# Moving the high-half rounding of the six lead-turn weight chunks from the Pool queue to the Activation queue

A Trainium2 kernel in raw Bass, reviewed for correctness before it was run.

## The reference

~~~python
import math
import jax, jax.numpy as jnp
from jax import lax
import numpy as np
D_MODEL = 1024
BATCH = 1
SEQ = 512
DEPTH = 1
N_HEADS_A = D_MODEL // 128
HEAD_DIM_A = 64
A_QK_WIDTH = N_HEADS_A * 2 * HEAD_DIM_A
A_V_WIDTH = N_HEADS_A * 2 * HEAD_DIM_A
N_HEADS_B = D_MODEL // 128
DK_B = 128
DV_B = 128
B_QK_WIDTH = N_HEADS_B * DK_B
B_V_WIDTH = N_HEADS_B * DV_B
CONV_B = 4
CHUNK_B = 64
N_BRANCH = 2
D_FF = ((8 * D_MODEL // 3 + 127) // 128) * 128
CONV_FF = 3
D_PLE = 256
N_BUCKETS = 32
MAX_DISTANCE = 128
Q_BLOCK = 128
EPS = 1e-6
NEG_INF = -1e30
SPLITS = (A_QK_WIDTH, A_QK_WIDTH, A_V_WIDTH, B_QK_WIDTH, B_QK_WIDTH, B_V_WIDTH, B_V_WIDTH, N_HEADS_B, N_HEADS_B, N_BRANCH * D_MODEL)
D_IN = sum(SPLITS)
kernel_name = "hybrid_diffattn_gdn_convffn_block"
def rmsnorm(x, g):
    xf = x.astype(jnp.float32)
    y = xf * lax.rsqrt(jnp.mean(xf * xf, axis=-1, keepdims=True) + EPS)
    return (y * g.astype(jnp.float32)).astype(x.dtype)
def l2norm(x):
    xf = x.astype(jnp.float32)
    return xf * lax.rsqrt(jnp.sum(xf * xf, axis=-1, keepdims=True) + EPS)
def causal_dwconv(x, w):
    K = w.shape[0]
    S = x.shape[1]
    xp = jnp.pad(x, ((0, 0), (K - 1, 0), (0, 0)))
    y = xp[:, 0:S] * w[0]
    for j in range(1, K):
        y = y + xp[:, j:j + S] * w[j]
    return y
def rel_bucket(rel):
    n = jnp.maximum(rel, 0)
    max_exact = N_BUCKETS // 2
    nf = jnp.maximum(n, 1).astype(jnp.float32)
    large = max_exact + (jnp.log(nf / max_exact) / math.log(MAX_DISTANCE / max_exact) * (N_BUCKETS - max_exact)).astype(jnp.int32)
    large = jnp.minimum(large, N_BUCKETS - 1)
    return jnp.where(n < max_exact, n, large)
def diff_attention(q, k, v, lam, bias_table):
    B, S, H, _, d = q.shape
    nb = S // Q_BLOCK
    qb = q.reshape(B, nb, Q_BLOCK, H, 2, d).transpose(1, 0, 2, 3, 4, 5)
    k_pos = jnp.arange(S)
    def block(args):
        idx, q_blk = args
        q_pos = idx * Q_BLOCK + jnp.arange(Q_BLOCK)
        rel = q_pos[:, None] - k_pos[None, :]
        bias = bias_table[rel_bucket(rel)].astype(jnp.float32).transpose(2, 0, 1)
        logits = jnp.einsum('bqhjd,bkhjd->bhjqk', q_blk, k, preferred_element_type=jnp.float32)
        logits = logits + bias[None, :, None]
        logits = jnp.where((rel >= 0)[None, None, None], logits, NEG_INF)
        probs = jax.nn.softmax(logits, axis=-1)
        w = probs[:, :, 0] - lam * probs[:, :, 1]
        return jnp.einsum('bhqk,bkhe->bqhe', w.astype(v.dtype), v)
    out = lax.map(block, (jnp.arange(nb), qb))
    return out.transpose(1, 0, 2, 3, 4).reshape(B, S, H, 2 * d)
def gated_delta_rule(q, k, v, g, beta):
    B, S, H, dk = q.shape
    dv = v.shape[-1]
    C = CHUNK_B
    N = S // C
    def to_chunks(t):
        return t.reshape(B, N, C, H, t.shape[-1]).transpose(1, 0, 3, 2, 4)
    q, k, v = to_chunks(q), to_chunks(k), to_chunks(v)
    g = jnp.cumsum(g.reshape(B, N, C, H).transpose(1, 0, 3, 2), axis=-1)
    beta = beta.reshape(B, N, C, H).transpose(1, 0, 3, 2)
    tril = jnp.tril(jnp.ones((C, C), dtype=bool))
    strict = jnp.tril(jnp.ones((C, C), dtype=bool), -1)
    decay = jnp.exp(jnp.where(tril, g[..., :, None] - g[..., None, :], -jnp.inf))
    k_beta = k * beta[..., None]
    v_beta = v * beta[..., None]
    kkT = jnp.einsum('nbhid,nbhjd->nbhij', k_beta, k)
    A = jnp.eye(C, dtype=jnp.float32) + jnp.where(strict, kkT * decay, 0.0)
    rhs = jnp.concatenate([v_beta, k_beta * jnp.exp(g)[..., None]], axis=-1)
    sol = lax.linalg.triangular_solve(A, rhs, left_side=True, lower=True, unit_diagonal=True)
    u = sol[..., :dv]
    w = sol[..., dv:]
    attn_intra = jnp.where(tril, jnp.einsum('nbhid,nbhjd->nbhij', q, k) * decay, 0.0)
    def step(state, inp):
        q_c, k_c, u_c, w_c, g_c, a_c = inp
        v_new = u_c - w_c @ state
        o = (q_c * jnp.exp(g_c)[..., None]) @ state + a_c @ v_new
        g_last = g_c[..., -1]
        k_dec = k_c * jnp.exp(g_last[..., None] - g_c)[..., None]
        state = state * jnp.exp(g_last)[..., None, None] + jnp.swapaxes(k_dec, -1, -2) @ v_new
        return state, o
    s0 = jnp.zeros((B, H, dk, dv), dtype=jnp.float32)
    _, o = lax.scan(step, s0, (q, k, u, w, g, attn_intra))
    return o.transpose(1, 0, 3, 2, 4).reshape(B, S, H, dv)
def setup_inputs(seed: int = 0) -> dict:
    key = jax.random.key(seed)
    ks = jax.random.split(key, 26)
    f32 = jnp.float32
    nrm = lambda k, shape, s: jax.random.normal(k, shape, f32) * s
    gain = lambda k, shape: 1.0 + 0.02 * jax.random.normal(k, shape, f32)
    dt = jnp.exp(jax.random.uniform(ks[10], (DEPTH, N_HEADS_B), f32, math.log(1e-3), math.log(1e-1)))
    return {
        "x": nrm(ks[0], (BATCH, SEQ, D_MODEL), 1.0),
        "p": nrm(ks[1], (DEPTH, BATCH, SEQ, D_PLE), 1.0),
        "w_in": nrm(ks[2], (DEPTH, D_MODEL, D_IN), D_MODEL ** -0.5),
        "attn_norm": gain(ks[3], (DEPTH, D_MODEL)),
        "qnorm_a": gain(ks[4], (DEPTH, HEAD_DIM_A)),
        "knorm_a": gain(ks[5], (DEPTH, HEAD_DIM_A)),
        "lam_a": nrm(ks[6], (DEPTH, 4, HEAD_DIM_A), 0.1),
        "subln_a": gain(ks[7], (DEPTH, 2 * HEAD_DIM_A)),
        "rel_bias": nrm(ks[8], (N_BUCKETS, N_HEADS_A), 0.3),
        "conv_b": nrm(ks[9], (DEPTH, CONV_B, 2 * B_QK_WIDTH + B_V_WIDTH), CONV_B ** -0.5),
        "a_log_b": jnp.log(jax.random.uniform(ks[11], (DEPTH, N_HEADS_B), f32, 1.0, 16.0)),
        "dt_bias_b": dt + jnp.log(-jnp.expm1(-dt)),
        "onorm_b": gain(ks[12], (DEPTH, DV_B)),
        "w_br_a": nrm(ks[13], (DEPTH, A_V_WIDTH, D_MODEL), A_V_WIDTH ** -0.5),
        "w_br_b": nrm(ks[14], (DEPTH, B_V_WIDTH, D_MODEL), B_V_WIDTH ** -0.5),
        "w_out": nrm(ks[15], (DEPTH, D_MODEL, D_MODEL), D_MODEL ** -0.5),
        "ffn_norm": gain(ks[16], (DEPTH, D_MODEL)),
        "w_up": nrm(ks[17], (DEPTH, D_MODEL, 2 * D_FF), D_MODEL ** -0.5),
        "conv_ff": nrm(ks[18], (DEPTH, CONV_FF, 2 * D_FF), CONV_FF ** -0.5),
        "conv_ff_bias": nrm(ks[19], (DEPTH, 2 * D_FF), 0.01),
        "w_down": nrm(ks[20], (DEPTH, D_FF, D_MODEL), D_FF ** -0.5),
        "ple_norm": gain(ks[21], (DEPTH, D_MODEL)),
        "w_ple_gate": nrm(ks[22], (DEPTH, D_MODEL, D_MODEL), D_MODEL ** -0.5),
        "w_ple_proj": nrm(ks[23], (DEPTH, D_PLE, D_MODEL), D_PLE ** -0.5),
    }
def reference(x, p, w_in, attn_norm, qnorm_a, knorm_a, lam_a, subln_a, rel_bias, conv_b, a_log_b, dt_bias_b, onorm_b, w_br_a, w_br_b, w_out, ffn_norm, w_up, conv_ff, conv_ff_bias, w_down, ple_norm, w_ple_gate, w_ple_proj):
    Bsz, S, _ = x.shape
    cuts = np.cumsum(SPLITS)[:-1].tolist()
    for i in range(DEPTH):
        lam_init = 0.8 - 0.6 * math.exp(-0.3 * i)
        h = rmsnorm(x, attn_norm[i])
        proj = h @ w_in[i]
        qa, ka, va, qb, kb, vb, zb, bb, ab, gl = jnp.split(proj, cuts, axis=-1)
        qa = rmsnorm(qa.reshape(Bsz, S, N_HEADS_A, 2, HEAD_DIM_A), qnorm_a[i]) * (HEAD_DIM_A ** -0.5)
        ka = rmsnorm(ka.reshape(Bsz, S, N_HEADS_A, 2, HEAD_DIM_A), knorm_a[i])
        lq = lam_a[i].astype(jnp.float32)
        lam = jnp.exp(jnp.sum(lq[0] * lq[1])) - jnp.exp(jnp.sum(lq[2] * lq[3])) + lam_init
        oa = diff_attention(qa, ka, va.reshape(Bsz, S, N_HEADS_A, 2 * HEAD_DIM_A), lam, rel_bias)
        oa = (rmsnorm(oa, subln_a[i]) * (1.0 - lam_init)).reshape(Bsz, S, A_V_WIDTH)
        qkv = jax.nn.silu(causal_dwconv(jnp.concatenate([qb, kb, vb], axis=-1), conv_b[i]))
        qb, kb, vb = jnp.split(qkv, [B_QK_WIDTH, 2 * B_QK_WIDTH], axis=-1)
        qb = l2norm(qb.reshape(Bsz, S, N_HEADS_B, DK_B)) * (DK_B ** -0.5)
        kb = l2norm(kb.reshape(Bsz, S, N_HEADS_B, DK_B))
        vb = vb.reshape(Bsz, S, N_HEADS_B, DV_B).astype(jnp.float32)
        beta = jax.nn.sigmoid(bb.astype(jnp.float32))
        g = -jnp.exp(a_log_b[i].astype(jnp.float32)) * jax.nn.softplus(ab.astype(jnp.float32) + dt_bias_b[i].astype(jnp.float32))
        ob = gated_delta_rule(qb, kb, vb, g, beta).astype(x.dtype)
        ob = (rmsnorm(ob, onorm_b[i]) * jax.nn.silu(zb.reshape(Bsz, S, N_HEADS_B, DV_B))).reshape(Bsz, S, B_V_WIDTH)
        gates = jax.nn.sigmoid(gl.reshape(Bsz, S, N_BRANCH, D_MODEL))
        mixed = gates[:, :, 0] * (oa @ w_br_a[i]) + gates[:, :, 1] * (ob @ w_br_b[i])
        x = x + mixed @ w_out[i]
        h = rmsnorm(x, ffn_norm[i])
        u = causal_dwconv(h @ w_up[i], conv_ff[i]) + conv_ff_bias[i]
        ug, uv = jnp.split(u, 2, axis=-1)
        x = x + (jax.nn.silu(ug) * uv) @ w_down[i]
        h = rmsnorm(x, ple_norm[i])
        x = x + jax.nn.sigmoid(h @ w_ple_gate[i]) * (p[i] @ w_ple_proj[i])
    return x
_drawn_inputs = setup_inputs
def setup_inputs(seed=0):
    import zlib
    import numpy as np
    out = dict(_drawn_inputs(seed))
    spreads = {}
    factors = {'attn_norm': 3.555,
     'qnorm_a': 7.974,
     'knorm_a': 6.906,
     'subln_a': 52.531,
     'onorm_b': 42.52,
     'ffn_norm': 12.279,
     'conv_ff_bias': 24.311,
     'ple_norm': 200.0,
     'rel_bias': 4.738,
     'p': 8.0,
     'w_ple_gate': 8.0,
     'w_ple_proj': 8.0}
    for name, (base, spread) in spreads.items():
        noise = np.random.default_rng([zlib.crc32(name.encode()), seed]).standard_normal(out[name].shape)
        drawn = base * np.exp(spread * noise) if base else spread * noise
        out[name] = __import__('jax').numpy.asarray(drawn.astype(out[name].dtype))
    for name, factor in factors.items():
        out[name] = (out[name] * factor).astype(out[name].dtype)
    return out
~~~

## The kernel before

This version passed the check below.

Parts that the change does not touch are left out, as marked.

~~~python
import math
from contextlib import ExitStack
import numpy as np
import concourse.bass as bass
from concourse import mybir
F32 = mybir.dt.float32
F32R = mybir.dt.float32r
ALU = mybir.AluOpType
ACT = mybir.ActivationFunctionType
AX_X = mybir.AxisListType.X
P = 128
T = 512
NT = T // P
D = 1024
KD = D // P
H = 8
HEAD = 64
SUB = 32
ROWS = 4 * H
STEPS = ((2, 3, 1, 3, 5, 1, 3, 5, 1, 4, 5), ((1, 1), (1, 1, 1), (1, 1, 1), (1, 1, 1)))
STEPS_LATE = ((2, 3, 1, 2, 4, 1, 2, 3, 1, 2, 2), ((0, 0), (1, 1, 1), (1, 1, 1), (1, 1, 1)))
STEPS_LAST = ((2, 3, 2, 3, 4, 1, 3, 3, 1, 2, 1), ((1, 1), (2, 2, 2), (2, 2, 2), (2, 2, 2)))
FF = 2816
KF = FF // P
PLE = 256
KP = PLE // P
PIECE = 2
EPS = 1e-6
NEG = -1e30
LAM_INIT = 0.8 - 0.6 * math.exp(0.0)
COLS = {"qa": 0, "ka": D, "va": 2 * D, "qb": 3 * D, "kb": 4 * D, "vb": 5 * D, "zb": 6 * D,
        "ba": 7 * D, "g0": 7 * D + 16, "g1": 8 * D + 16}
C_ID, C_FLIP, C_CUM, C_HALF, C_ONES, C_MASK, C_HOT = 0, 1, 2, 3, 4, 5, 6
CONST_COLS = C_HOT * P + 384
LINE = 384
PA_ATTN, PA_FFN, PA_PLE, PA_CONV, PA_QN, PA_KN, PA_SUB, PA_ON = 0, 8, 16, 24, 120, 121, 122, 123
PA_TAP = (128, 128 + 44, 256)
PA_FBIAS = 256 + 44
# ... lines 39 to 65 left out
class Segment:
    def __init__(self, stream, turns, slots, banks):
        self.first, self.turns, self.slots, self.banks = stream.count, turns, slots, banks
        self.slot0, self.bank0 = dict(stream.slot), dict(stream.bank)
        stream.count += turns * len(slots)
        for s in slots:
            stream.slot[s] = stream.slot.get(s, 0) + turns
        for b in banks:
            stream.bank[b] = stream.bank.get(b, 0) + turns
    def at(self, n, turn=0):
        turn, n = turn + n // len(self.slots), n % len(self.slots)
        s, b = self.slots[n], self.banks[n]
        return Chunk(turn * len(self.slots) + (self.first + n), s,
                     turn * self.slots.count(s) + (self.slot0.get(s, 0) + self.slots[:n].count(s) + 1),
                     b, turn * self.banks.count(b) + (self.bank0.get(b, 0) + self.banks[:n].count(b)))
FIRST = ("qa", "ka", "va")
TURN = ("qb", "vb", "qa", "ka", "va", "zb")
LATE = ("qb", "vb", "zb")
KEY_BANKS = (5, 6, 7)
HEAD_BANKS = (1, 0, 2)
AHEAD = {"qa": 2, "ka": 2, "va": 2, "qb": 1, "vb": 1, "zb": 1}
class Stream:
    def __init__(self):
# ... lines 89 to 93 left out
        self.keys = heads(H)
        self.first = heads(len(FIRST))
        self.lead = heads(len(TURN))
        self.heads = [heads(len(TURN)) for _ in range(H - 2)]
        self.late = heads(len(LATE))
        slots, four = [(self.count + i) % 4 for i in range(4)], [0, 1, 2, 3]
        self.mix_a = Segment(self, KD // 2, slots, [2, 1, 3, 0])
# ... lines 101 to 110 left out
FFN_PARTS = (8, 8, 6)
FFN_FIRST = (0, 8, 16)
FFN_ORDER = (("up", 0), ("up", 1), ("down", 0), ("up", 2), ("down", 1), ("down", 2))
FFN_HALF = (0, 1, 0)
def build(nc, x, p, w_in, attn_norm, qnorm_a, knorm_a, lam_a, subln_a, rel_bias, conv_b, a_log_b,
# ... lines 116 to 119 left out
    with ctx:
        def sb(name, shape, dt=F32, stack=ctx):
            return stack.enter_context(nc.sbuf_tensor(name, shape, dt))
        sems = {}
        def sem(name):
            if name not in sems:
                sems[name] = ctx.enter_context(nc.semaphore(name))
# ... lines 127 to 138 left out
        LOW, UP = slice(0, HEAD), slice(HEAD, P)
# ... lines 140 to 175 left out
        first.close()
        lead = ExitStack()
        dd = sb("dd", [P, ROWS, HEAD], F32, lead)
        xs = sb("xs", [P, SUB, SUB], F32, lead)
        li = sb("li", [P, SUB, SUB], F32, lead)
        prod = sb("prod", [P, 256], F32, lead)
        lt6 = sb("lt6", [P, ROWS, HEAD], F32, lead)
        lead.close()
        lead = ExitStack()
        sb("dd_again", [P, ROWS, HEAD], F32, lead)
        dec2 = sb("dec2", [P, NT, P], F32, lead)
        crow2 = sb("crow2", [P, NT, P], F32, lead)
        lead.close()
        lead = ExitStack()
        zb, sqo = (sb(n, [P, T], F32, lead) for n in ("zb", "sqo"))
        qeg, at_, vbt, kdec = (sb(n, [P, NT, P], F32, lead) for n in ("qeg", "at_", "vbt", "kdec"))
        state = sb("state", [P, P], F32, lead)
        lead.close()
        sb("lead_room", [P, 25 * 256], F32, ws)
        silu = [sb(f"silu{n}", [P, T], F32, ws) for n in range(2)]
# ... lines 196 to 225 left out
        bank = [ctx.enter_context(nc.psum_tensor(f"bank{b}", [P, T], F32)) for b in range(8)]
# ... lines 227 to 233 left out
        dram_rows = nc.dram_tensor("cum_rows_out", (NT * H, P), F32, kind="Internal").ap()
        dram_line = nc.dram_tensor("bias_line", (H, LINE), F32, kind="Internal").ap()
# ... lines 236 to 253 left out
        IN_BANKS = (3, 4, 5, 1, 2, 7)
        @block.sync
        def _(sp):
            def load(c, w, col0, k=KD, row0=0):
                if not isinstance(c.number, int):
                    split = sp.to_reg(c.number - 3)
                    sp.wait_ge(sem("consts_in"), 16)
                    sp.wait_ge(low_ready, split)
                elif c.number > 3:
                    sp.wait_ge(low_ready, c.number - 3)
# ... lines 264 to 303 left out
            for n in range(5, H):
                load(stream.keys.at(n), w_in0, COLS["kb"] + n * P)
                key_rows(n - 3)
            for n, name in enumerate(FIRST):
                load(stream.first.at(n), w_in0, COLS[name])
                key_rows(n + 5)
            for n, name in enumerate(TURN):
                load(stream.lead.at(n), w_in0, COLS[name] + (AHEAD[name] - 1) * P)
                if n == 0:
                    rows_of(0)
            for h in range(H - 2):
                for n, name in enumerate(TURN):
                    if n == 2:
                        rows_of(h + 1)
                    load(stream.heads[h].at(n), w_in0, h * P + (COLS[name] + AHEAD[name] * P))
            for n, name in enumerate(LATE):
                if n == 1:
                    rows_of(H - 1)
                load(stream.late.at(n), w_in0, COLS[name] + (H - 2 + AHEAD[name]) * P)
            for seg, gate, branch in ((stream.mix_a, COLS["g0"], bra0), (stream.mix_b, COLS["g1"], brb0)):
                with sp.Fori(0, KD // 2) as n:
                    for q in range(2):
                        load(seg.at(q, n), w_in0, n * (2 * P) + (gate + q * P))
                    for q in range(2):
                        load(seg.at(2 + q, n), branch, n * (2 * P) + q * P)
            sp.wait_ge(sem("ob_done"), H + 1)
            for t in range(NT):
                sp.dma_start(x_back[:, t, :], x[0, t * P:(t + 1) * P, :]).then_inc(sem("x_back_in"), 16)
            with sp.Fori(0, KD // 4) as n:
                for q in range(4):
                    load(stream.out.at(q, n), wout0, n * (4 * P) + q * P)
            for name, part in FFN_ORDER:
                if name == "up":
                    with sp.Fori(0, FFN_PARTS[part] // 2) as n:
                        for q in range(4):
                            first = (FFN_FIRST[part] + q // 2) * P + (q % 2) * FF
                            load(stream.up[part].at(q, n), w_up0, n * (2 * P) + first)
                    if part == 0:
                        sp.wait_ge(product_ready, stream.up[0].first)
                        sp.dma_start(p_tok[:, :, :], p[0, 0].rearrange("(t q) c -> q t c", q=P)).then_inc(sem("p_in"), 16)
                else:
                    with sp.Fori(0, KD // 4) as n:
                        for q in range(4):
                            load(stream.down[part].at(q, n), w_down0, n * (4 * P) + q * P,
                                 FFN_PARTS[part], FFN_FIRST[part] * P)
            with sp.Fori(0, KD // 2) as n:
                for q in range(4):
                    c = stream.ple.at(q, n)
                    if q % 2 == 0:
                        load(c, gate0, n * (2 * P) + (q // 2) * P)
                    else:
                        load(c, proj0, n * (2 * P) + (q // 2) * P, KP)
            with sp.Fori(0, KD) as n:
                sp.wait_ge(sem("y_ready"), n + 1)
                sp.dma_start(out[0, :, bass.ds(n * P, P)].rearrange("(t p) c -> p t c", p=P),
                             y_tok[:, :, bass.ds(n * P, P)]).then_inc(sem("stored"), 16)
            sp.wait_ge(sem("stored"), 16 * KD)
        @block.gpsimd
        def _(pool):
            def split(c, k=KD):
                pool.wait_ge(high_ready, c.number + 1)
                for k0 in range(0, k, PIECE):
                    ks = slice(k0, min(k0 + PIECE, k))
                    ins = pool.tensor_tensor(wlo[c.slot][:, ks, :], raw[c.slot][:, ks, :],
                                             whi[c.slot][:, ks, :].bitcast(F32), ALU.subtract)
                ins.then_inc(low_ready, 1)
            def both(c):
                if isinstance(c.number, int):
                    come, multiplied = c.arrival * 16, c.number - 3
                else:
                    come, multiplied = pool.to_reg(c.arrival * 16), pool.to_reg(c.number - 3)
                    pool.wait_ge(sem("consts_in"), 16)
                pool.wait_ge(arrived[c.slot], come)
                if not isinstance(multiplied, int) or multiplied > 0:
                    pool.wait_ge(product_ready, multiplied)
                pool.tensor_copy(whi[c.slot][:, :, :], raw[c.slot][:, :, :]).then_inc(high_ready, 1)
                split(c)
            pool.memset(o_a[:, 1:H + 1, :], 0.0).then_inc(sem("xf_set"), 1)
            for c in [stream.ba.at(0)] + [stream.keys.at(n) for n in range(H)]:
                both(c)
            for c in [stream.first.at(n) for n in range(len(FIRST))] + [stream.lead.at(n) for n in range(len(TURN))]:
                both(c)
            for h in range(H - 2):
                for n in range(len(TURN)):
                    both(stream.heads[h].at(n))
                    if h == 0 and n == 0:
                        pool.wait_ge(sem("turned_back"), 2)
                        pool.wait_ge(low_ready, stream.heads[0].at(0).number + 1)
                        for b in range(2):
                            pool.tensor_copy(xf[strip(b), :, strip(b)], li[strip(b), :, :]).then_inc(sem("xf_set"), 1)
                            pool.wait_ge(sem("xf_set"), b + 2)
            for n in range(len(LATE)):
                both(stream.late.at(n))
            for n in range(13):
                both(stream.mix_a.at(n))
            for n in range(13, 16):
                split(stream.mix_a.at(n))
            segments = [(stream.mix_b, [KD] * 4), (stream.out, [KD] * 4)]
            for name, part in FFN_ORDER:
                if name == "up":
                    segments.append((stream.up[part], [KD] * 4))
                else:
                    segments.append((stream.down[part], [FFN_PARTS[part]] * 4))
            segments.append((stream.ple, [KD, KP] * 2))
            for seg, ks in segments:
                with pool.Fori(0, seg.turns) as n:
                    for q in range(4):
                        split(seg.at(q, n), ks[q])
        @block.tensor
        def _(pe):
            for name in ("a_turned", "a_scores"):
                pe.sem_inc(sem(name), 1)
            def gemm(c, x_hi, x_lo, k=KD, x0=0, more=None, ready=None):
                pe.wait_ge(low_ready, c.number + 1)
                if not isinstance(c.uses, int) or c.uses > 0:
                    pe.wait_ge(bank_free[c.bank], c.uses)
                acc = bank[c.bank][:, :]
                for i in range(k):
                    if ready is not None:
                        pe.wait_ge(sem(ready[0]), ready[1] + i + 1)
                    for n, (w, xx) in enumerate(((whi, x_hi), (whi, x_lo), (wlo, x_hi))):
                        last = i == k - 1 and n == 2
                        mm = pe.matmul(acc, w[c.slot][:, i, :], xx[:, x0 + i, :],
                                       start=(i == 0 and n == 0), stop=last)
                    if i < k - 1:
                        yield
                if more is not None:
                    mm = more(acc)
                mm.then_inc(product_ready, 1)
                yield
            def run(*gens):
                for g in gens:
                    for _ in g:
                        pass
            class Fill:
                def __init__(self, *gens):
                    self.gens = list(gens)
                def step(self, n=1):
                    for _ in range(n):
                        while self.gens:
                            try:
                                next(self.gens[0])
                                break
                            except StopIteration:
                                self.gens.pop(0)
                def rest(self):
                    while self.gens:
                        self.step()
            pe.wait_ge(sem("consts_in"), 16)
            for t in range(NT):
                if t == NT - 1:
                    pe.wait_ge(sem("params_in"), 16 * 13)
                    pe.transpose(bank[0][:, 0:124], prow[0:124, 0, :], ident[0:124, 0:124])
                    pe.transpose(bank[0][:, P:P + 88], prow[0:88, 1, :], ident[0:88, 0:88])
                    pe.transpose(bank[0][:, 2 * P:2 * P + 88], prow[0:88, 2, :],
                                 ident[0:88, 0:88]).then_inc(sem("params_T"), 1)
                pe.wait_ge(sem("x_normed"), t + 1)
                for c in range(len(IN_BANKS)):
                    mm = pe.transpose(bank[IN_BANKS[c]][:, t * P:(t + 1) * P], x_tok[:, t, c * P:(c + 1) * P], ident)
                    if t == NT - 1:
# ... lines 464 to 466 left out
            pe.matmul(bank[6][0:H, 0:LINE], tab[:, :], hot[:, :], start=True, stop=True).then_inc(sem("line_mm"), 1)
            for c in range(len(IN_BANKS), KD):
                pe.wait_ge(sem("h_split"), c - len(IN_BANKS) + 1)
                for t in range(NT):
                    mm = pe.transpose(bank[IN_BANKS[c % len(IN_BANKS)]][:, t * P:(t + 1) * P], x_tok[:, t, c * P:(c + 1) * P], ident)
                mm.then_inc(sem("x_T"), 1)
            run(gemm(stream.ba.at(0), hn_hi, hn_lo, ready=("h_split", 0)))
            f = Fill(*[gemm(stream.keys.at(n), hn_hi, hn_lo) for n in range(H)],
                     *[gemm(stream.first.at(n), hn_hi, hn_lo) for n in range(len(FIRST))])
            f.step(2)
            pe.wait_ge(sem("ba_gates"), 1)
# ... lines 478 to 567 left out
            HALF = ROWS // 2
# ... lines 569 to 743 left out
            def fill_of(seg, names, h=0):
                return [gemm(seg.at(n, h), hn_hi, hn_lo) for n in range(len(names))]
            def place(seg, names, h=0):
                return lambda name: seg.at(names.index(name), h)
            lead_turn(place(stream.lead, TURN), fill_of(stream.lead, TURN))
            for h in range(H - 2):
                turn(h, place(stream.heads[h], TURN), fill_of(stream.heads[h], TURN))
            turn(H - 2, place(stream.late, LATE), fill_of(stream.late, LATE) + [gemm(stream.mix_a.at(0, 0), hn_hi, hn_lo)],
                 more_a=False, steps=STEPS_LATE)
# ... lines 753 to 834 left out
        def _(act):
# ... lines 836 to 843 left out
            def rsqrt(dst, src, scale, name, value):
                link(nc.scalar.activation(dst, src, ACT.Ln, bias=sm[:, 28:29], scale=scale))
                done(nc.scalar.activation(dst, dst, ACT.Exp, scale=-0.5), name, value)
            def high(c):
                act.wait_ge(arrived[c.slot], c.arrival * 16)
                if not isinstance(c.number, int) or c.number > 3:
# ... lines 850 to 875 left out
            for c in range(KD):
                act.wait_ge(sem("x_T"), c + 1)
                done(nc.scalar.activation(hn_hi[:, c, :], bank[IN_BANKS[c % len(IN_BANKS)]][:, :], ACT.Copy,
                                          scale=pt[:, PA_ATTN + c:PA_ATTN + c + 1]), "h_high", c + 1)
            def prep_qk(h, n, c):
# ... lines 881 to 952 left out
                if h > 0:
                    act.wait_ge(sem("zb_ready"), h)
                done(nc.scalar.activation(s, bank[c.bank][:, :], ACT.Exp, scale=-1.0), bank_free[c.bank], c.uses + 1)
                sigmoid(s, "z_sigmoid", h + 1)
            def square_q(h):
                act.wait_ge(sem("q_silu"), h + 1)
                if h > 1:
                    act.wait_ge(sem("ob_mixed"), h - 1)
                link(nc.scalar.activation(sqb[h % 2][:, :], qb[:, :], ACT.Square))
            def k_copy(h):
                act.wait_ge(sem("kb_T"), h + 1)
                if h > 0:
                    act.wait_ge(sem("kb_read"), h)
                done(nc.scalar.activation(kT[:, :, :], tiles(6), ACT.Copy), "k_copied", h + 1)
            def key_norms():
                act.wait_ge(sem("k_sums"), 1)
                link(nc.scalar.activation(kln[:, :], ksum[:, :], ACT.Ln, bias=sm[:, 28:29]))
                link(nc.scalar.activation(kroot[:, :], kln[:, :], ACT.Exp, scale=0.5))
                done(nc.scalar.activation(kz[:, :], kln[:, :], ACT.Exp, scale=-1.0), "k_root", 1)
            def ob_r(h):
                act.wait_ge(sem("ob_sum"), h + 1)
                done(nc.scalar.activation(sqo[:, :], bank[5][:, :], ACT.Ln, bias=sm[:, 30:31], scale=1.0 / P),
                     "ob_sum_read", h + 1)
                done(nc.scalar.activation(sqo[:, :], sqo[:, :], ACT.Exp, scale=-0.5), "ob_r", h + 1)
            def head_exps(h):
                act.wait_ge(sem("rows_in"), 16 * (h + 1))
                if h > 0:
                    act.wait_ge(sem("qeg"), h)
                nc.scalar.activation(egl[:, h % 2, :, :], crow[:, :, P - 1:P], ACT.Exp)
                done(nc.scalar.activation(eg[:, :, :], crow[:, :, :], ACT.Exp), "eg", h + 1)
            def decay_exp(h):
                act.wait_ge(sem("rows_read"), h + 1)
                done(nc.scalar.activation(dec[:, :, :], dec[:, :, :], ACT.Exp), "dec", h + 1)
            def key_decay(h):
                act.wait_ge(sem(f"key_rows{h % 2}"), 16 * (h // 2 + 1))
                if h > 1:
                    act.wait_ge(sem("lower"), h - 1)
                for t in range(NT):
                    ins = nc.scalar.activation(decs[h % 2][:, t, :], crows[h % 2][:, t, :], ACT.Relu,
                                               bias=gates[:, G_CUM, t, h:h + 1], scale=-1.0)
                done(ins, "key_rows_read", h + 1)
                done(nc.scalar.activation(decs[h % 2][:, :, :], decs[h % 2][:, :, :], ACT.Exp, scale=-1.0), "key_dec", h + 1)
            def diagonals(h):
                m = slice(h * NT, (h + 1) * NT)
                act.wait_ge(sem("lower"), h + 1)
                nc.scalar.activation(dd[strip(1), m, 0:SUB], dd[strip(1), m, SUB:2 * SUB], ACT.Copy)
                done(nc.scalar.activation(dd[strip(3), m, 0:SUB], dd[strip(3), m, SUB:2 * SUB], ACT.Copy), "diagonals", h + 1)
            def place_rows():
                act.wait_ge(sem("xf_set"), 1)
                act.wait_ge(sem("turned_back"), 1)
                for b in (1, 0):
                    done(nc.scalar.activation(xf[strip(b), :, HEAD + SUB * b:HEAD + SUB * (b + 1)], dd[strip(b), :, 0:SUB], ACT.Copy),
                         "placed", 2 - b)
            def place_columns():
                act.wait_ge(sem("turned_back"), 2)
                for b in (2, 3):
                    done(nc.scalar.activation(xf[strip(b), :, strip(b)], li[strip(b), :, :], ACT.Copy), "placed", b + 1)
            def attention_square(h):
                act.wait_ge(sem("a_out"), h + 1)
                done(nc.scalar.activation(pr[1][:, :], bank[3][:, :], ACT.Square), "oa_sq", h + 1)
            def attention_root(h):
                act.wait_ge(sem("oa_sum"), h + 1)
                rsqrt(pr[1][:, :], bank[4][:, :], 1.0 / P, "oa_r", h + 1)
            def pair_copy(g):
                b = (5, 7)[g]
                act.wait_ge(sem("inverse_u"), g + 1)
                m = slice(g * ROWS // 2, (g + 1) * ROWS // 2)
                nc.scalar.activation(dd[strip(1), m, 0:SUB], groups(b, SUB)[strip(1), :, :], ACT.Copy)
                done(nc.scalar.activation(dd[strip(3), m, 0:SUB], groups(b, SUB)[strip(3), :, :], ACT.Copy), "inverse_ui", g + 1)
            def half_copy(g):
                b = (5, 7)[g % 2]
                act.wait_ge(sem("inverse_u"), g + 3)
                done(nc.scalar.activation(lt6[UP, 8 * g:8 * g + 8, :], groups(b, HEAD)[UP, :, :], ACT.Copy), "inverse_ui", g + 3)
            def lead_turn(at):
                softmax(0, 0)
                keep_w(0, 0)
                first_tap(0, 0, at("qb"))
                softmax(0, 1)
                keep_w(0, 1)
                first_tap(0, 2, at("vb"))
                head_exps(0)
                softmax(0, 2)
                silu_exp(0, 0)
                keep_w(0, 2)
                k_copy(0)
                prep_qk(1, 0, at("qa"))
                softmax(0, 3)
                silu_exp(0, 2)
                prep_r(1, 0, at("qa"))
                keep_w(0, 3)
                v_copy(0)
                prep_qk(1, 1, at("ka"))
                attention_square(0)
                square_q(0)
                place_rows()
                pair_copy(0)
                pair_copy(1)
                place_columns()
                attention_root(0)
                prep_r(1, 1, at("ka"))
                half_copy(0)
                half_copy(1)
                prep_v(1, at("va"))
                half_copy(2)
                half_copy(3)
                decay_exp(0)
            def turn(h, at, gate_at, attention=True, more_a=True):
                a = h + 1
                if not attention:
                    act.wait_ge(sem("oa_done"), H + 1)
                    for k in range(H):
                        done(nc.scalar.activation(oa_hi[:, k, :], o_a[:, k, :], ACT.Copy), "o_high", k + 1)
                if attention:
                    softmax(a, 0)
                if h > 0:
                    ob_r(h - 1)
                if attention:
                    keep_w(a, 0)
                gate_z(h, gate_at("zb"))
                if attention:
                    first_tap(a, 0, at("qb"))
                    softmax(a, 1)
                    keep_w(a, 1)
                    silu_exp(a, 0)
                    softmax(a, 2)
                    first_tap(a, 2, at("vb"))
                    head_exps(a)
                    keep_w(a, 2)
                    k_copy(a)
                    if more_a:
                        prep_qk(h + 2, 0, at("qa"))
                    square_q(a)
                    softmax(a, 3)
                    silu_exp(a, 2)
                    keep_w(a, 3)
                    v_copy(a)
                    if more_a:
                        prep_r(h + 2, 0, at("qa"))
                        prep_qk(h + 2, 1, at("ka"))
                    attention_square(a)
                    decay_exp(a)
                    attention_root(a)
                else:
                    gate_a(0)
                    gate_a(1)
                if more_a:
                    prep_r(h + 2, 1, at("ka"))
                act.wait_ge(sem("ob_mm"), h + 1)
                if h > 0:
                    act.wait_ge(sem("ob_done"), h + 1)
                done(nc.scalar.activation(sqo[:, :], bank[6][:, :], ACT.Square), "ob_sq", h + 1)
                if more_a:
                    prep_v(h + 2, at("va"))
                if not attention:
                    gate_a(2)
                    gate_a(3)
            def gate_a(n):
                c, g = stream.mix_a.at(n % 2, n // 2), sqr[n % 2][:, :]
                act.wait_ge(product_ready, c.number + 1)
                if n >= 2:
                    act.wait_ge(sem("ga_used"), n - 1)
                done(nc.scalar.activation(g, bank[c.bank][:, :], ACT.Exp, scale=-1.0), bank_free[c.bank], c.uses + 1)
                link(nc.scalar.activation(g, g, ACT.Ln, bias=sm[:, 29:30]))
                done(nc.scalar.activation(g, g, ACT.Exp, scale=-1.0), "ga_made", n + 1)
            def place(seg, names, h=0):
                return lambda name: seg.at(names.index(name), h)
            for h in range(H):
                first_tap(h, 1, stream.keys.at(h))
                if h == 1:
                    act.wait_ge(sem("g_cum"), 1)
                    link(nc.scalar.activation(plane(G_EXP), plane(G_CUM), ACT.Exp))
                    act.wait_ge(sem("g_cum"), 2)
                    link(nc.scalar.activation(plane(G_KD), plane(G_T), ACT.Exp))
                silu_exp(h, 1)
                if h > 1:
                    diagonals(h - 2)
                if h > 0:
                    key_decay(h - 1)
            diagonals(H - 2)
            key_decay(H - 1)
            prep_qk(0, 0, stream.first.at(0))
            diagonals(H - 1)
            prep_r(0, 0, stream.first.at(0))
            prep_qk(0, 1, stream.first.at(1))
            key_norms()
            prep_r(0, 1, stream.first.at(1))
            prep_v(0, stream.first.at(2))
            places = [place(stream.lead, TURN)] + [place(stream.heads[h], TURN) for h in range(H - 2)] + [place(stream.late, LATE)]
            lead_turn(places[0])
            for h in range(H - 2):
                turn(h, places[h + 1], places[h])
            turn(H - 2, places[H - 1], places[H - 2], more_a=False)
            turn(H - 1, None, places[H - 1], attention=False, more_a=False)
            ob_r(H - 1)
            def mix(seg, n, made, used, ahead, own=2):
                for q in range(2):
                    c = seg.at(q, n)
                    act.wait_ge(product_ready, c.number + 1)
                    act.wait_ge(sem(used), n * 2 + (q - 1 + ahead))
                    done(nc.scalar.activation(sg[q][:, :], bank[c.bank][:, :], ACT.Sigmoid), bank_free[c.bank], c.uses + 1)
                    act.sem_inc(sem(made), 1)
                    if q < own:
                        high(seg.at(q + 3, n))
                if own == 0:
                    act.wait_ge(low_ready, seg.at(5, n).number)
                for q in range(2, 4):
                    high(seg.at(q + 3, n))
            act.wait_ge(sem("ga_used"), 4)
            mix(stream.mix_a, 2, "ga_made", "ga_used", 0, own=0)
            act.wait_ge(sem("ob_done"), H + 1)
            for k in range(H):
                done(nc.scalar.activation(ob_hi[:, k, :], o_b[:, k, :], ACT.Copy), "o_high", H + k + 1)
            with act.Fori(3, KD // 2) as n:
                mix(stream.mix_a, n, "ga_made", "ga_used", 0)
            act.wait_ge(sem("ga_used"), KD)
            with act.Fori(0, KD // 2) as n:
                mix(stream.mix_b, n, "gb_made", "gb_used", 2)
            def split_x1(stage, n, gain):
                act.wait_ge(sem("x1_ready"), stage * KD + n + 1)
                done(nc.scalar.activation(hn_hi[:, n, :], x1[:, n, :], ACT.Copy, scale=pt[:, gain + n:gain + n + 1]),
                     "n_high", stage * KD + n + 1)
                if n >= 2:
                    act.wait_ge(sem("n_acc"), stage * (KD - 2) + max(n - 2, 1))
                s = (sqn, (s0, tn))[stage][n % 2]
                done(nc.scalar.activation(s[:, :], x1[:, n, :], ACT.Square), "n_sq", stage * KD + n + 1)
            for n in range(KD):
                split_x1(0, n, PA_FFN)
                high(stream.out.at(n + 3))
            def norm_r(stage):
                act.preload_act_table_set("natural_log_exp_and_others")
                act.wait_ge(sem("n_sum"), stage + 1)
                rsqrt(rs[:, :], bank[4][:, :], 1.0 / D, "n_r", stage + 1)
            norm_r(0)
            act.preload_act_table_set("sigmoid_and_others")
            for name, part in FFN_ORDER:
                if name == "up":
                    seg = stream.up[part]
                    for pair in range(FFN_PARTS[part]):
                        f = FFN_FIRST[part] + pair
                        for q, u, v in ((0, u0, vr0), (1, u1, vr1)):
                            high(seg.at(2 * pair + q + 3))
                            act.wait_ge(sem("vr_ready"), 2 * f + q + 1)
                            done(nc.scalar.activation(u[:, :], v[:, :], ACT.Identity, bias=col(PA_FBIAS + q * KF, f),
                                                      scale=col(PA_TAP[2] + q * KF, f)), "u_made", 2 * f + q + 1)
                        act.wait_ge(sem("u_conv"), f + 1)
                        done(nc.scalar.activation(s0[:, :], u0[:, :], ACT.Sigmoid), "u_sig", f + 1)
                        act.wait_ge(sem("u_gated"), f + 1)
                        done(nc.scalar.activation(fa_hi[:, 8 * FFN_HALF[part] + pair, :], tn[:, :], ACT.Copy),
                             "fa_hi", f + 1)
                    if part == 0:
                        for c in range(KP):
                            act.wait_ge(sem("p_T"), c + 1)
                            done(nc.scalar.activation(p_hi[:, c, :], bank[5 + c][:, :], ACT.Copy), "p_high", c + 1)
                elif part < 2:
                    with act.Fori(0, stream.down[part].turns) as n:
                        for q in range(4):
                            high(stream.down[part].at(q + 3, n))
                else:
                    for n in range(KD):
                        high(stream.down[part].at(n + 3))
                        split_x1(1, n, PA_PLE)
            norm_r(1)
            act.preload_act_table_set("sigmoid_and_others")
            def ple_turn(n, ahead):
                for q in range(4):
                    if q < ahead:
                        high(stream.ple.at(q + 3, n))
                    if q % 2 == 0:
                        k = n * 2 + q // 2
# ... lines 1222 to 1227 left out
        def _(dve):
# ... lines 1229 to 1251 left out
            V = nc.vector
# ... lines 1253 to 1265 left out
            for c in range(KD):
# ... lines 1267 to 1269 left out
                dve.wait_ge(sem("h_high"), c + 1)
                done(V.scalar_tensor_tensor(out=hn_lo[:, c, :], in0=bank[IN_BANKS[c % len(IN_BANKS)]][:, :],
                                            scalar=pt[:, PA_ATTN + c:PA_ATTN + c + 1],
                                            in1=hn_hi[:, c, :].bitcast(F32), op0=ALU.mult, op1=ALU.subtract),
# ... lines 1274 to 1559 left out
            LINKS = {}
            lead_turn(place(stream.lead, TURN))
            for h in range(H - 2):
                turn(h, place(stream.heads[h], TURN))
            turn(H - 2, place(stream.late, LATE), more_a=False)
            turn(H - 1, None, attention=False, more_a=False)
# ... lines 1566 to 1701 left out
_INS = ["x", "p", "w_in", "attn_norm", "qnorm_a", "knorm_a", "lam_a", "subln_a", "rel_bias", "conv_b",
        "a_log_b", "dt_bias_b", "onorm_b", "w_br_a", "w_br_b", "w_out", "ffn_norm", "w_up", "conv_ff",
        "conv_ff_bias", "w_down", "ple_norm", "w_ple_gate", "w_ple_proj"]
def kernel(**inputs):
# ... lines 1706 to 1710 left out
    args = [nc.dram_tensor(n, a.shape, mybir.dt.from_np(a.dtype), kind="ExternalInput").ap()
            for n, a in arrays.items()]
    args.append(nc.dram_tensor("out_0", (1, T, D), F32, kind="ExternalOutput").ap())
# ... lines 1714 to 1717 left out
~~~

## The change

Each weight chunk is split into a rounded high part `whi` and a remainder `wlo` before its three-pass matmul. For the six lead chunks, Pool did both the copy and the subtraction. The change gives the copy to ScalarE through `high(stream.lead.at(n))`, at points where an earlier chunk has just been consumed, and leaves only `split` on Pool. This shortens Pool's chain ahead of the lead turn and lets the weight gemms start sooner.

~~~diff
--- before.py
+++ after.py
@@ -380,10 +380,12 @@
                 split(c)
             pool.memset(o_a[:, 1:H + 1, :], 0.0).then_inc(sem("xf_set"), 1)
             for c in [stream.ba.at(0)] + [stream.keys.at(n) for n in range(H)]:
                 both(c)
-            for c in [stream.first.at(n) for n in range(len(FIRST))] + [stream.lead.at(n) for n in range(len(TURN))]:
-                both(c)
+            for n in range(len(FIRST)):
+                both(stream.first.at(n))
+            for n in range(len(TURN)):
+                split(stream.lead.at(n))
             for h in range(H - 2):
                 for n in range(len(TURN)):
                     both(stream.heads[h].at(n))
                     if h == 0 and n == 0:
@@ -1026,17 +1028,20 @@
             def lead_turn(at):
                 softmax(0, 0)
                 keep_w(0, 0)
                 first_tap(0, 0, at("qb"))
+                high(stream.lead.at(3))
                 softmax(0, 1)
                 keep_w(0, 1)
                 first_tap(0, 2, at("vb"))
+                high(stream.lead.at(4))
                 head_exps(0)
                 softmax(0, 2)
                 silu_exp(0, 0)
                 keep_w(0, 2)
                 k_copy(0)
                 prep_qk(1, 0, at("qa"))
+                high(stream.lead.at(5))
                 softmax(0, 3)
                 silu_exp(0, 2)
                 prep_r(1, 0, at("qa"))
                 keep_w(0, 3)
@@ -1132,12 +1137,15 @@
             key_decay(H - 1)
             prep_qk(0, 0, stream.first.at(0))
             diagonals(H - 1)
             prep_r(0, 0, stream.first.at(0))
+            high(stream.lead.at(0))
             prep_qk(0, 1, stream.first.at(1))
             key_norms()
             prep_r(0, 1, stream.first.at(1))
+            high(stream.lead.at(1))
             prep_v(0, stream.first.at(2))
+            high(stream.lead.at(2))
             places = [place(stream.lead, TURN)] + [place(stream.heads[h], TURN) for h in range(H - 2)] + [place(stream.late, LATE)]
             lead_turn(places[0])
             for h in range(H - 2):
                 turn(h, places[h + 1], places[h])
~~~

## The check

The check is the build for the chip, then a run in the instruction-level simulator with its race detector on. The run must end, and the outputs must be finite and agree with the reference within bounds. The ways it can end:

A. it passes
B. a data race: two accesses to the same memory (SBUF, PSUM or DRAM) that nothing orders, a PSUM bank conflict among them
C. a semaphore race: a wait that different increments can meet, or an increment or clear that is not ordered with a wait and can change what the wait sees
D. deadlock or hang: instructions wait on each other for ever, whether the build finds the cycle, the simulator stops, or the run times out
E. NaN or inf turns up in an output or on the way
F. wrong values: finite, but they differ from the reference by more than the check allows
G. a read of memory that was never written or still holds another tile's data, or an access out of bounds
H. the build refuses the kernel: no space, an operand or instruction that the hardware rules do not allow, or a check of the builder such as low-precision accumulation
I. the chip stops the program with an error

## The review, before the run

Chunk numbers, taking `ba` as chunk 0 as Pool's order suggests: keys are 1–8, `first` is 9–11, `lead` is 12–17, and `heads[0]` starts at 18. There are four slots, so chunk 12 reuses the slot of chunk 8.

**`whi`, `raw`, `wlo` (safe if the counts mean what they say).**
- ScalarE's `high(12)` waits for `arrived`. The visible `c.number > 3` guard presumably leads to `product_ready >= 9`, which means gemm 8 has finished reading the slot.
- Pool's `split(12)` no longer waits on `product_ready` itself. It waits `high_ready >= 13`, which includes ScalarE's increment, so the write to `wlo` still follows gemm 8.
- The DMA of chunk 16 waits `low_ready >= 13`, after both readers of `raw` for chunk 12.

**Deadlock (looks safe).**
- `high(12)`, `high(13)` and `high(14)` follow the last visible ScalarE steps on chunks 9, 10 and 11. `high(15)`, `high(16)` and `high(17)` follow `first_tap` of chunk 12, `first_tap` of chunk 13 and `prep_qk` of chunk 14.
- With three head banks in rotation, gemm 15 already needed chunk 12's bank released, so the new edge adds little.
- The loads of 15, 16 and 17 need `low_ready` 12, 13 and 14, all reachable.
- `rows_of(0)` stands between loads 12 and 13. Its waits are hidden, but `key_decay(H - 1)` and `diagonals(H - 1)` are already behind ScalarE by then.

**Return to Pool (safe).** `both(18)` follows `split(17)`, which waits `high_ready >= 18`. All six ScalarE increments have therefore landed before Pool increments again.

**Handover to ScalarE (least trusted).** `high_ready` is one counter that now has two producers. Pool's `both(10)` issues `tensor_copy(...).then_inc(high_ready, 1)`, and `split(10)` then waits `pool.wait_ge(high_ready, c.number + 1)`, that is 11. That wait is meant to see Pool's own copy finish. `both(11)` does the same at 12.

ScalarE issues `high(stream.lead.at(0))` after `prep_r(0, 0, stream.first.at(0))`.
- What it visibly knows there is gemm 9 complete: `product_ready` 10, hence `low_ready` 10, hence ten Pool increments.
- Chunk 12's arrival adds only `low_ready >= 9`.
- Its wait on chunk 10 (`prep_qk(0, 1, stream.first.at(1))`) and its wait on chunk 11 (`prep_v`) come after the increment.

With `high_ready` at 10, ScalarE's increment for chunk 12 could, as far as the visible lines show, make it 11. `split(10)` would then pass before Pool's own copy into `whi` has completed, unless the hidden PE section orders its wait first. The same holds for the wait at 12. On the visible lines, an increment counted for chunk 12 can thus meet a wait meant for chunk 10 or 11.

In practice Pool is probably well ahead: `both(11)` needs only `product_ready >= 8` and its arrival. The values would then come out right, but nothing visible states the order.

The older handover has exactly the missing line. In `mix` with `own == 0`, ScalarE runs `act.wait_ge(low_ready, seg.at(5, n).number)` before its first `high`, so every earlier Pool chunk is split before ScalarE increments. The lead handover has no `act.wait_ge(low_ready, 12)`.

One thing could close this: the hidden PE section. If PE steps into gemm 11, which waits `low_ready >= 12`, before the sum matmul that `prep_r(0, 0)` waits on, the order follows transitively. A natural schedule interleaves gemm 10, the q sum, gemm 11 and the k sum, which would cover chunk 10 but not chunk 11.

**Semaphore totals.** Six increments moved from one queue to the other and none was lost. `low_ready` still has Pool as its only producer, so PE and the load queue see a clean count.

**Numerics.** ScalarE's Copy into `whi` is the form already used for later chunks, and the remainder is computed from the value actually stored.

**Shapes, space and initialisation.** No tile, index or dtype is new.

Chances: A 0.31, B 0.06, C 0.55, D 0.05, E 0.005, F 0.01, G 0.005, H 0.005, I 0.005.

Forecast: C

## The result

The version failed with a semaphore race.

~~~text
SemaphoreRace: Activation (I-6469) increments semaphore 104:w_high from 12 to 13 and is not ordered after Pool (I-782)'s wait for it >= 12, which can be met by Pool (I-780) (incremented it to 12) and also by this update: on hardware the wait may pass after either.
~~~

## The repair

A later version passed the same check. Against the failing version:

~~~diff
--- before.py
+++ after.py
@@ -1132,18 +1132,19 @@
                 if h > 1:
                     diagonals(h - 2)
                 if h > 0:
                     key_decay(h - 1)
             diagonals(H - 2)
             key_decay(H - 1)
             prep_qk(0, 0, stream.first.at(0))
             diagonals(H - 1)
             prep_r(0, 0, stream.first.at(0))
+            act.wait_ge(low_ready, stream.lead.at(0).number)
             high(stream.lead.at(0))
             prep_qk(0, 1, stream.first.at(1))
             key_norms()
             prep_r(0, 1, stream.first.at(1))
             high(stream.lead.at(1))
             prep_v(0, stream.first.at(2))
             high(stream.lead.at(2))
             places = [place(stream.lead, TURN)] + [place(stream.heads[h], TURN) for h in range(H - 2)] + [place(stream.late, LATE)]
             lead_turn(places[0])
~~~

## Why

**The fault.** `high_ready` is one counter, and the change brings in its second producer, ScalarE, at an earlier point without ordering the two there. The tool calls it `w_high`. That name is not in the printed code, but the values fit it.

Before the lead chunks Pool takes the copies of `ba` (1), the keys (8) and `first` (3), which makes 12 increments. The last of these comes from `both(stream.first.at(2))`, which takes the count from 11 to 12. Inside that call, `split(c)` runs `pool.wait_ge(high_ready, c.number + 1)`. With `ba` as chunk 0, `first.at(2)` is chunk 11 and the wait is for 12. That wait is meant to see Pool's own `tensor_copy` into `whi` finish.

The 13th increment used to be Pool's as well. The change gives it to ScalarE through `high(stream.lead.at(0))`. This is the update "from 12 to 13" in the message.

**Why nothing orders them.**
- In the new code this call stands after `prep_r(0, 0, stream.first.at(0))` and before `prep_qk(0, 1, stream.first.at(1))`.
- The visible facts known there are the result of chunk 9 and the arrival of chunk 12.
- Chunk 9's gemm waits `low_ready >= 10`. The load of chunk 12 waits `low_ready >= 9`.
- Neither says that Pool has passed its wait for 12, which belongs to chunk 11.
- The ScalarE step that consumes chunk 11, `prep_v(0, stream.first.at(2))`, comes later in the same queue.

A legal order is therefore the following. Pool's copy of chunk 10 brings the count to 11, and its copy of chunk 11 is still in flight. ScalarE's increment for chunk 12 makes the count 12, and `split` of chunk 11 passes on the wrong event. In the simulated run Pool did reach 12 first and ScalarE made it 13. The detector objects because nothing forces that order.

**Why the earlier version passed.** Pool made all these increments itself. At the later handover, in `mix` with `own == 0`, ScalarE runs `act.wait_ge(low_ready, seg.at(5, n).number)` before its first `high`. For `n = 2` that is the number of the first `mix_a` chunk taken from Pool, the fourteenth. The lead handover lacked this line.

**The repair.** It adds one line, `act.wait_ge(low_ready, stream.lead.at(0).number)`, before `high(stream.lead.at(0))`. The number is 12. In the printed code only Pool raises `low_ready`, and its 12th increment sits on the last subtraction of chunk 11's `split`. That subtraction follows the wait for `high_ready >= 12` in Pool's queue. So once ScalarE passes, every earlier Pool wait on `high_ready` has passed too.

This is a cure: it adds the missing order and does not merely hide the report. The later ScalarE increments are covered by queue order. The new wait closes no visible cycle, because Pool's work on chunk 11 waits for its arrival, for `product_ready` and for Pool's own copy, not for chunk 12's high half.

The positions of the other five `high` calls and the `split` loop on Pool did not have to change.

**Not settled.** The tool names only the wait for 12. Whether the wait for 11 was also unordered depends on TensorE lines left out above. Placing both `high(stream.lead.at(0))` and `high(stream.lead.at(1))`, in this order, after `prep_v(0, stream.first.at(2))` might also give the order, at the price of delay (not run).

## On a chip

The tool says that on hardware the wait may pass after either increment; if ScalarE's came first, `split` could subtract a `whi` chunk whose copy had not finished. The Trainium skill's page "GPSIMD Engine Reference" says that completion gates whoever waits on the semaphore and does not hold back the next Pool instruction, but its measured stale reads concern partitions written by a different core, whereas this copy and subtraction use the same partitions. Wrong data is therefore possible but not shown, and Pool, which needs little for chunk 11, would probably be ahead in practice.

## The review in hindsight

The review was right. The deciding step was to treat `high_ready` as "one counter that now has two producers" and then to ask what ScalarE provably knows at `high(stream.lead.at(0))`. It counted ten Pool increments as known, against the 12 that Pool's waits need.

It then compared this with the older handover and named the absent line, `act.wait_ge(low_ready, 12)`. That is the repair's line with its number filled in.

It also tested its own suspicion against the left-out TensorE section. It concluded that a likely schedule "would cover chunk 10 but not chunk 11". The tool names the wait for 12, which is chunk 11's. The worked example used the wait for 11 instead, and the run does not show whether that one was unordered.

## What to carry to other kernels

Adding up the totals is not enough, because a wait for N accepts any increment that brings the count to N or more. The handover that passed here makes the new producer wait on a semaphore which the old producer raises after the last of those waits. If the kernel already has such a handover elsewhere, compare the new one with it line by line.
